# A change to a kernel

A Trainium2 kernel in Tile. Each change is traced through the code before it is run; then its result is given, and at the end why.

## The inputs

From the reference program:

~~~python
D_MODEL = 1024
BATCH = 1
SEQ = 256
DEPTH = 1
CHUNK = 64
Q_BLOCK = 128
SB_HEADS = 8
SB_HEAD_DIM = 64
SB_WIDTH = SB_HEADS * SB_HEAD_DIM
RW_HEADS = 8
RW_HEAD_DIM = 64
RW_WIDTH = RW_HEADS * RW_HEAD_DIM
W_LORA = 64
A_LORA = 64
G_LORA = 128
GN_EPS = RW_HEAD_DIM * 1e-5
N_BRANCH = 2
SB_COLS = 3 * SB_WIDTH
RW_COLS = 3 * RW_WIDTH + W_LORA + A_LORA + G_LORA
GATE_COLS = N_BRANCH * D_MODEL
IN_COLS = SB_COLS + RW_COLS + GATE_COLS
D_FF = ((8 * D_MODEL + 3 * 256 - 1) // (3 * 256)) * 256
RMS_EPS = 1e-6
MEM_LEN = 256
ATT_WIDTH = D_MODEL // 2
HEAD_DIM = 64
N_ATT_HEADS = ATT_WIDTH // HEAD_DIM
CONV_WIDTH = D_MODEL - ATT_WIDTH
CONV_K = 3
DILATED_PATTERNS = ((128, 1), (512, 4), (2048, 16))
N_MEM_HEADS = 4
MEM_HEAD_DIM = D_MODEL // N_MEM_HEADS
D_FF_2 = 4 * D_MODEL
NORM_EPS = 1e-6
NEG_INF = -1e30
IN_COLS_2 = 3 * ATT_WIDTH + 3 * CONV_WIDTH
_drawn_inputs = setup_inputs
def setup_inputs(seed=0):
    out = dict(first_inputs(seed))
    for name, value in second_inputs(seed + 1).items():
        if name != "x":
            out[name + "_2"] = value
    return out
def setup_inputs(seed=0):
    import zlib
    import numpy as np
    out = dict(_drawn_inputs(seed))
    spreads = {}
    factors = {'lnx_b': 4.558,
     'g_mix_2': 6.088,
     'g_attn_out_2': 8.0,
     'g_conv_out_2': 8.0,
     'g_xattn_2': 8.0,
     'g_mem_2': 8.0,
     'g_mlp_2': 7.439,
     'g_final_2': 2.725}
    for name, (base, spread) in spreads.items():
        noise = np.random.default_rng([zlib.crc32(name.encode()), seed]).standard_normal(out[name].shape)
        drawn = base * np.exp(spread * noise) if base else spread * noise
        out[name] = __import__('jax').numpy.asarray(drawn.astype(out[name].dtype))
    for name, factor in factors.items():
        out[name] = (out[name] * factor).astype(out[name].dtype)
    return out
~~~

## The kernel

This version passes the check below. Parts that the changes do not touch are left out, as marked.

~~~python
import math
from contextlib import ExitStack
import concourse.bass as bass
import concourse.tile as tile
from concourse import mybir
from concourse._compat import with_exitstack
F32 = mybir.dt.float32
F32R = mybir.dt.float32r
BF16 = mybir.dt.bfloat16
AF = mybir.ActivationFunctionType
ALU = mybir.AluOpType
AX = mybir.AxisListType
PSUM = bass.MemoryType.PSUM
DRAM = bass.MemoryType.DRAM
P = 128
T = 256
D = 1024
KC = D // P
KS = 4
FFN_FIRST = [("w_ffn_gate", 0), ("w_ffn_up", 0), ("w_ffn_gate", 1), ("w_ffn_up", 1)]
SW = KS * 256
AHEAD = 3
T2 = 4
HD = 64
NH = 8
NP = NH // 2
# ... lines 27 to 31 left out
VECS = [
    ("norm_mix_pre", 8), ("b_gate", 16), ("mu_rw", 14), ("a0", 4), ("k_k", 4), ("k_a", 4),
    ("r_k", 4), ("lnx_w", 4), ("lnx_b", 4), ("norm_mix_post", 8), ("norm_ffn_pre", 8),
    ("norm_ffn_post", 8), ("g_mix_2", 8), ("conv_w_2", 12), ("g_attn_out_2", 4),
    ("g_conv_out_2", 4), ("g_xattn_2", 8), ("g_mem_2", 8), ("g_mlp_2", 8), ("g_final_2", 8),
# ... lines 37 to 55 left out
WEIGHTS = {
    "w_rw": (1024, 1792), "w_sb": (1024, 1536), "w_gate": (1024, 2048), "w_sb_out": (512, 1024),
    "w_rw_out": (512, 1024), "w_o": (1024, 1024), "w_ffn_gate": (1024, FF),
    "w_ffn_up": (1024, FF), "w_ffn_down": (FF, 1024), "w_in_2": (1024, 3072),
    "w_out_2": (1024, 1024), "w_q_mem_2": (1024, 1024), "w_kv_mem_2": (1024, 2048),
    "w_o_mem_2": (1024, 1024), "w_up_2": (1024, 4096), "w_down_2": (4096, 1024),
}
def slabs(rows, cols):
    out, off = [], 0
    for c in range(0, cols, 256):
        for k in range(0, rows // P, KS):
            m = min(KS, rows // P - k)
            out.append((off, k, m, c))
# ... lines 69 to 72 left out
class Net:
    def __init__(self, ctx, tc, io, dbg=None):
        self.tc, self.nc, self.io = tc, tc.nc, io
# ... lines 76 to 79 left out
        pool = lambda name, bufs=1, **k: ctx.enter_context(tc.tile_pool(name=name, bufs=bufs, **k))
        self.keep = pool("keep")
        self.pr = pool("wraw", 3)
        self.ph = pool("whi", 4)
        self.pl = pool("wlo", 4)
        self.cst = self.keep.tile([P, NRES], F32, name="cst")
# ... lines 86 to 94 stand in the diff
        return self.cst[:, o:o + n]
    def load_c(self, pool, name):
        o, w = COFF[name]
        t = pool.tile([P, w], F32, name=name)
        self.nc.scalar.dma_start(t, self.io["cst"][:, o:o + w])
        return t
    def v(self, name, i):
        o = VOFF[name] + i
        return self.vec[:, o:o + 1]
    def dump(self, name, ap):
        if self.dbg is not None:
            self.dbg(self, name, ap)
    def _chain(self, ins):
        if self.last_table is not None:
            self.tc.add_manual_dep(
                ins.ins, self.last_table.name,
                mybir.DependencyInfo(mybir.DependencyClass.NoSync, mybir.DependencyReason.DATA),
                reason="table order")
        self.last_table = ins.ins
    def table(self, name):
        self._chain(self.nc.scalar.preload_act_table_set(name))
    def act(self, out, in_, func, **k):
        self._chain(self.nc.scalar.activation(out, in_, func, **k))
# ... lines 118 to 125 stand in the diff
            name, i = self.queue.pop(0)
            self.ready.append((name, i, self.slab(name, i)))
    def slab(self, name, i):
        nc = self.nc
# ... lines 130 to 132 left out
        hi = self.ph.tile([P, SW], F32R, tag="whi", name="whi")
        lo = self.pl.tile([P, SW], F32R, tag="wlo", name="wlo")
        nc.sync.dma_start(raw[:, :w], self.io[name][off:off + P * w].rearrange("(p n) -> p n", p=P))
        nc.scalar.copy(hi[:, :w], raw[:, :w])
        nc.vector.tensor_sub(lo[:, :w], raw[:, :w], hi[:, :w].bitcast(F32))
# ... lines 138 to 151 stand in the diff
    def bank(self):
        return self.pmm.tile([P, 2, T], F32, tag="mm", name="mm")
    def block(self, ps, name, g, b, xh, xl, tok):
        per = blocks(name)
        self.fetch(AHEAD)
        which, i, (hi, lo, k0, m) = self.ready.pop(0)
        assert (which, i) == (name, g * per + b), (which, i, name, g, b)
        for c in range(2):
            cc = slice(c * P, (c + 1) * P)
            for k in range(m):
                for t, (w, a) in enumerate(((hi, xh), (hi, xl), (lo, xh))):
                    first = b == 0 and c == 0 and k == 0 and t == 0
                    last = b == per - 1 and c == 1 and k == m - 1 and t == 2
                    if tok:
# ... lines 166 to 168 left out
                    self.nc.tensor.matmul(ps[:, c, :], lhsT, rhs, start=first, stop=last,
                                          skip_group_check=True)
    def ax(self, name):
        return self.pax.tile([P, 512], F32, tag="ax", name=name)
    def sx(self, name):
        return self.psx.tile([P, 512], F32, tag="sx", name=name)
    def mm(self, out, lhsT, rhs, start=True, stop=True):
        self.nc.tensor.matmul(out, lhsT, rhs, start=start, stop=stop, skip_group_check=True)
    def split(self, src, hi, lo):
# ... lines 178 to 187 stand in the diff
        if acc is None:
            return sq
# ... lines 190 to 201 stand in the diff
        self.act(r, lg, AF.Exp, scale=-0.5)
        if square is not None:
            self.act(square, lg, AF.Exp, scale=-1.0)
        return r
    def rstd_tok(self, pool, acc, width):
        pr = self.ax("rtok")
        for t in range(2):
            self.mm(pr[:, t:t + 1], acc[:, t * P:(t + 1) * P], self.ones[:, 0:1], start=t == 0)
        rt = pool.tile([P, 2], F32, name="rt")
# ... lines 211 to 225 stand in the diff
        for i, s in enumerate(src):
            h = pool.tile([P, 2, T], F32, tag="t2", name="nh", bufs=T2)
            for j in range(2):
                self.nc.vector.scalar_tensor_tensor(
                    h[:, j, :], s[:, j, :], self.v(gname, 2 * i + j), r, op0=ALU.mult, op1=ALU.mult)
            self.split(h, hi[:, 2 * i:2 * i + 2, :], lo[:, 2 * i:2 * i + 2, :])
def pair(t):
    return t.rearrange("p (o t) -> p o t", o=1).to_broadcast([P, 2, T])
def pairs(t):
    return [t[:, i:i + 2, :] for i in range(0, t.shape[1], 2)]
@with_exitstack
def network(ctx, tc, io, out, dbg=None):
    nc = tc.nc
    n = Net(ctx, tc, io, dbg)
    keep = n.keep
    eps = keep.tile([P, 4], F32, name="eps")
    nc.vector.memset(eps[:, 0:1], EPS)
    nc.vector.memset(eps[:, 1:2], 1.0)
    nc.vector.memset(eps[:, 2:3], GN_EPS)
    nc.vector.memset(eps[:, 3:4], 10.0 * math.log(2.0))
    n.ones = keep.tile([P, P], F32, name="ones")
    nc.vector.memset(n.ones, 1.0)
# ... lines 248 to 254 stand in the diff
    for g in range(2, FF // 256):
        n.plan(("w_ffn_gate", [g]), ("w_ffn_up", [g]))
# ... lines 257 to 265 stand in the diff
    first(n)
    tmp = ctx.enter_context(tc.tile_pool(name="tmp", bufs=1, reuse_waits="tile"))
    n.psum(ctx, mm=4, ax=4)
    res = ctx.enter_context(tc.tile_pool(name="res", bufs=1, reuse_waits="tile"))
    n.x = res.tile([P, KC, T], F32, name="x")
    nc.scalar.dma_start(n.x.rearrange("p c t -> p (c t)"), io["x"])
    with ExitStack() as mid:
        mem = mid.enter_context(tc.tile_pool(name="mem", bufs=1, reuse_waits="tile"))
# ... lines 274 to 295 stand in the diff
        def B(name, *shape):
            return b4.tile([P, *(shape or (NP, T))], F32, tag="b4", name=name)
        xin = [S("x0"), S("x1")]
# ... lines 299 to 305 stand in the diff
        lora, gup = lg[:, 0, :], lg[:, 1, :]
        nc.sync.dma_start(lora, n.io["lora"])
        nc.sync.dma_start(gup, n.io["g_up"])
        wx = S("wx", 2, 512)
# ... lines 310 to 337 stand in the diff
        for h in range(2):
            ps = n.ax("wraw")
            n.mm(ps, xs[0:64, 0, h * P:(h + 1) * P], lora[0:64, :])
# ... lines 341 to 344 left out
        for i in range(2):
            ps = n.ax("apre")
            for c in range(2):
                j = 2 * i + c
                n.mm(ps[:, c * T:(c + 1) * T], lora[64:128, j * P:(j + 1) * P], xs[64:128, 0, :],
                     start=c == 0)
                n.act(aT[:, j, :], ps[:, c * T:(c + 1) * T], AF.Sigmoid, bias=n.v("a0", j))
        n.act(xs[:, 1, :], xs[:, 1, :], AF.Sigmoid)
        gT = S("g")
        for i in range(2):
            ps = n.ax("gpre")
            for c in range(2):
                j = 2 * i + c
                n.mm(ps[:, c * T:(c + 1) * T], gup[:, j * P:(j + 1) * P], xs[:, 1, :], start=c == 0)
            nc.scalar.copy(gT[:, 2 * i:2 * i + 2, :], ps.rearrange("p (c t) -> p c t", c=2))
        n.table("natural_log_exp_and_others")
        lam = -math.exp(-0.5)
        EP = s4.tile([P, 4 * NP, CH + 1], F32, tag="rv", name="EP", bufs=3)
        nc.vector.memset(EP[:, :, 0:1], 1.0)
        EN = S("EN")
        for i in range(2):
            ps = n.ax("cum")
# ... lines 367 to 371 left out
            n.act(EP[:, 8 * i:8 * i + 8, 1:], ps.rearrange("p (c t) -> p c t", t=CH), AF.Exp,
                  scale=lam)
            n.act(EN[:, 2 * i:2 * i + 2, :], ps.rearrange("p (c t) -> p c t", c=2), AF.Exp,
                  scale=-lam)
# ... lines 376 to 379 left out
        DP = one.tile([P, 2, NP, CH], F32, name="DP")
# ... lines 381 to 385 left out
        for j in range(NP):
            nc.scalar.activation(kk[:, j, :], kf[:, j, :], AF.Copy, scale=n.v("k_k", j))
        for i in range(2):
            ps = n.ax("kss")
# ... lines 390 to 394 left out
            n.act(cl, cl, AF.Ln, scale=float(2 ** 20))
            n.act(cl, cl, AF.Exp, scale=-0.5, bias=n.kkb)
# ... lines 397 to 404 left out
        for j in range(NP):
            nc.vector.tensor_scalar(aT[:, j, :], aT[:, j, :], 1.0, n.v("k_a", j),
                                    op0=ALU.subtract, op1=ALU.mult)
        nc.vector.scalar_tensor_tensor(aT, aT, 1.0, kf, op0=ALU.add, op1=ALU.mult)
# ... lines 409 to 417 left out
        for h in range(2):
            for q in range(2):
                ps = n.ax("tr")
# ... lines 421 to 430 left out
        rT, vT = (s4.tile([P, NP, T], F32, tag="rv", name=k, bufs=3) for k in "rv")
# ... lines 432 to 467 left out
        for h in range(2):
            for j in range(NP):
                psn = n.ax("nv")
                for r_ in range(2):
                    rr = slice(64 * r_, 64 * r_ + 64)
                    ar = AR[h][rr, j, :, :].rearrange("p a s -> p (a s)")
                    ps = n.ax("mgnh")
# ... lines 475 to 478 left out
                    nh = tmp.tile([P, 2, P], F32, tag="c1", name="nhm", bufs=3)
                    nc.vector.tensor_mul(nh.rearrange("p a s -> p (a s)"), ps[:, T:], n.c("wmask"))
                    vs = Vt[:, h, j, rr]
                    n.mm(psn[:, rr], nh[:, 0, :], vs, start=r_ == 0)
                    n.mm(psn[rr, P:2 * P], vs, nh[:, 1, :], start=False)
                nc.scalar.copy(RX[h][:, j, 1, :], psn[:, 0:P])
                nc.scalar.copy(Y0[:, j, h * P:(h + 1) * P], psn[:, P:2 * P])
        qs, ks, vs_ = B("qs"), B("ks"), B("vs", 2, 512)
        for g in range(2):
            ps = n.group("w_sb", g, n.xh, n.xl)
            nc.scalar.activation(qs[:, 2 * g:2 * g + 2, :], ps, AF.Copy, scale=HD ** -0.5)
        for g in range(2):
            ps = n.group("w_sb", 2 + g, n.xh, n.xl)
            nc.scalar.copy(ks[:, 2 * g:2 * g + 2, :], ps)
        for g in range(2):
            ps = n.group("w_sb", 4 + g, n.xh, n.xl, tok=True)
# ... lines 495 to 504 left out
        Ti = one.tile([P, 16, 32], F32, name="Ti")
        o, w = COFF["eyeT"]
        nc.scalar.dma_start(Ti.rearrange("p c t -> p (c t)"), n.io["cst"][:, o:o + w])
# ... lines 508 to 526 left out
        nc.scalar.dma_start(sbf, n.io["cst"][:, o:o + w])
        sbm = one.tile([P, 384], BF16, name="sbm")
        nc.scalar.copy(sbm, sbf)
        idb = one.tile([P, P], BF16, name="idb")
        nc.scalar.copy(idb, n.c("ident"))
        sh = b4.tile([P, NP, T], F32R, tag="b4", name="sh")
        sl = b4.tile([P, NP, T], F32R, tag="b4", name="sl")
        for j in range(NP):
            po = n.sx("po")
            for r_ in range(2):
                rr = slice(64 * r_, 64 * r_ + 64)
                pz = n.sx("pz")
# ... lines 539 to 544 left out
                n.act(ab, ab, AF.Exp, scale=-1.0)
                n.act(ab, ab, AF.Ln, bias=n.one)
# ... lines 547 to 550 left out
                n.act(wt, pz[:, :384], AF.Exp)
                hc = slice((2 * j + r_) * 64, (2 * j + r_) * 64 + 64)
                n.mm(po[rr, 0:T], vs_[:, 0, hc], wt[:, 0:T])
                n.mm(po[rr, P:T], vs_[:, 1, hc], wt[:, T:384], start=False)
            of = tmp.tile([P, T], F32, tag="sb1", name="of", bufs=1)
            nc.vector.tensor_copy(of, po[:, :T])
            n.dump(f"o_sb{j}", of)
            n.split(of, sh[:, j, :], sl[:, j, :])
        Sd = [one.tile([P, NP, P], F32, name=f"Sd{c}") for c in range(3)]
        Ac = [one.tile([P, NP, P], F32, name=f"Ac{c}") for c in range(2)]
        for t in (*Sd, *Ac):
            nc.gpsimd.memset(t, 0.0)
        def solve(h):
            X = RX[h]
            for q in range(2):
                px = n.ax("px")
                for i in range(4):
                    u = 4 * q + i
# ... lines 569 to 572 left out
                nc.scalar.copy(x0.rearrange("p i s -> p (i s)"), px)
                py = n.ax("py")
# ... lines 575 to 577 left out
                nc.scalar.copy(y1.rearrange("p i s -> p (i s)"), py)
                for i in range(4):
                    n.mm(px[:, i * P:(i + 1) * P], TT[h][:, 4 * q + i, :], y1[:, i, :], start=False)
                src = px.rearrange("p (j r a s) -> p j r a s", j=2, r=2, a=2)
                for i in range(2):
                    for r_ in range(2):
                        (nc.scalar.copy if r_ else nc.vector.tensor_copy)(
                            X[:, 2 * q + i, :, 64 * r_:64 * r_ + 64], src[:, i, r_])
            pg = n.ax("pg")
            py = n.ax("pgu")
# ... lines 588 to 598 left out
        def state(c, X, prev):
            h, cc = c // 2, slice(CH * (c % 2), CH * (c % 2) + CH)
            if prev is not None:
                pa = n.ax("pa")
                for j in range(NP):
                    n.mm(pa[:, j * P:(j + 1) * P], X[cc, j, 0, :], BK[h][cc, j, 0, :], start=j == 0)
                for r_ in range(2):
                    rr = slice(64 * r_, 64 * r_ + 64)
                    nc.vector.tensor_sub(
                        Ac[c - 1][rr, :, rr], DP[rr, c - 1, :, :],
                        pa[rr, :].rearrange("p (j s) -> p j s", j=NP)[:, :, rr])
            pb = n.ax("pb")
# ... lines 611 to 614 left out
            if prev is not None:
                for j in range(NP):
                    n.mm(pb[:, j * P:(j + 1) * P], Ac[c - 1][:, j, :], prev[:, j, :], start=False)
            for r_ in range(2):
                rr = slice(64 * r_, 64 * r_ + 64)
                (nc.scalar.copy if r_ else nc.vector.tensor_copy)(
                    Sd[c][rr, :, rr], pb[rr, :].rearrange("p (j s) -> p j s", j=NP)[:, :, rr])
            return Sd[c]
        def outputs(h):
            cs = [c for c in (2 * h, 2 * h + 1) if c > 0]
            ps = n.ax("ys")
            w = len(cs) * CH
            tt = slice(cs[0] * CH, (h + 1) * P)
            for j in range(NP):
                for i, c in enumerate(cs):
                    n.mm(ps[:, j * w + i * CH:j * w + (i + 1) * CH], Sd[c - 1][:, j, :],
# ... lines 631 to 636 left out
        outputs(0)
        X1 = solve(1)
        state(2, X1, s2)
# ... lines 640 to 658 stand in the diff
            nc.vector.tensor_mul(o, ps, o)
        n.table("natural_log_exp_and_others")
        yc, gw, gb = S("yc"), S("gw"), S("gb")
        nc.sync.dma_start(flat(gw), park[0])
        nc.sync.dma_start(flat(gb), park[1])
        oh = s4.tile([P, NP, T], F32R, tag="rv", name="oh", bufs=3)
        ol = s4.tile([P, NP, T], F32R, tag="rv", name="ol", bufs=3)
        for i in range(2):
            ii = slice(2 * i, 2 * i + 2)
            ps = n.ax("mean")
            n.mm(ps, n.c("blk"), Y0[:, ii, :])
            yi = yc[:, ii, :]
            nc.vector.scalar_tensor_tensor(yi, ps.rearrange("p (c t) -> p c t", c=2), -1.0 / HD,
                                           Y0[:, ii, :], op0=ALU.mult, op1=ALU.add)
            sq = tmp.tile([P, 2, T], F32, tag="c2", name="ysq", bufs=3)
            nc.scalar.activation(sq, yi, AF.Square)
            pv = n.ax("var")
            n.mm(pv, n.c("blk"), sq)
            lv = tmp.tile([P, 2, T], F32, tag="c2", name="lgv", bufs=3)
            n.act(lv, pv.rearrange("p (c t) -> p c t", c=2), AF.Ln, bias=n.gneps, scale=1.0 / HD)
            n.act(lv, lv, AF.Exp, scale=-0.5)
            nc.vector.tensor_mul(yi, yi, lv)
            nc.vector.tensor_mul(yi, yi, gw[:, ii, :])
# ... lines 682 to 726 stand in the diff
            nc.vector.tensor_mul(s, pg, r)
            n.act(s, s, AF.Silu)
            pu = banks[2 * g + 1] if g < 2 else n.group("w_ffn_up", g, n.xh, n.xl)
            m = tmp.tile([P, 2, T], F32, tag="t2", name="m", bufs=T2)
            nc.vector.tensor_mul(m, pu, r)
# ... lines 732 to 738 stand in the diff
    m = mem.tile([P, KC, T], F32, tag="f", name="mraw")
    nc.scalar.dma_start(m.rearrange("p c t -> p (c t)"), n.io["mem"])
    mh = mem.tile([P, KC, T], F32R, name="memh")
# ... lines 742 to 767 stand in the diff
        for g in range(2):
            nc.vector.tensor_mul(k[:, 2 * g:2 * g + 2, :], banks[2 + g], r)
        for g in range(2):
            ps = n.group("w_in_2", 4 + g, n.xh, n.xl, tok=True)
            for t in range(2):
                nc.scalar.activation(v[:, t, g * 256:(g + 1) * 256], ps[:, t, :], AF.Copy,
                                     scale=rt[:, t:t + 1])
        at = pool.tile([P, NP, T], F32, name="at")
        dil = n.load_c(pool, "dil").rearrange("p (h s) -> p h s", h=2)
        for j in range(NP):
            po = n.ax("po")
            for r_ in range(2):
                rr = slice(64 * r_, 64 * r_ + 64)
                pz = n.ax("pz")
# ... lines 782 to 786 left out
                for h, cols in enumerate((slice(0, P), slice(P, P + T))):
# ... lines 788 to 790 left out
                    n.act(w[:, cols], sc[:, cols], AF.Exp, scale=-1.0, bias=st[:, h:h + 1],
                          accum_out=st[:, 2 + h:3 + h])
                nc.vector.reciprocal(st[:, 4:6], st[:, 2:4])
                for h, cols in enumerate((slice(0, P), slice(P, P + T))):
                    nc.vector.tensor_scalar(w[:, cols], w[:, cols], st[:, 4 + h:5 + h], None,
                                            op0=ALU.mult)
                pt = n.ax("pt")
# ... lines 798 to 801 left out
                nc.scalar.copy(wt, pt[:, :384])
                hc = slice((2 * j + r_) * 64, (2 * j + r_) * 64 + 64)
                n.mm(po[rr, 0:T], v[:, 0, hc], wt[:, 0:T])
# ... lines 805 to 810 stand in the diff
        cv = pool.tile([P, NP, T], F32, name="cv")
        nc.vector.memset(u[:, :, 0:2], 0.0)
        for g in range(2):
            ps = n.group("w_in_2", 6 + g, n.xh, n.xl)
            nc.vector.tensor_mul(bg[:, 2 * g:2 * g + 2, :], ps, r)
        for g in range(2):
            ps = n.group("w_in_2", 8 + g, n.xh, n.xl)
            nc.vector.tensor_mul(cg[:, 2 * g:2 * g + 2, :], ps, pair(r2))
        for g in range(2):
            gg = slice(2 * g, 2 * g + 2)
# ... lines 821 to 857 stand in the diff
                    n.mm(pz[:, t * T:(t + 1) * T], q[:, c, t * P:(t + 1) * P], kT[:, 2 * h + c, :],
                         start=t == 0 and c == 0)
            st = tmp.tile([P, 8], F32, tag="st", name="st", bufs=4)
            w = tmp.tile([P, 2, T], F32, tag="t2", name="w", bufs=T2)
            nc.vector.tensor_reduce(st[:, 0:2], pz.rearrange("p (t s) -> p t s", t=2), axis=AX.X,
                                    op=ALU.min)
            nc.vector.tensor_mul(st[:, 0:2], st[:, 0:2], rt)
            for t in range(2):
                n.act(w[:, t, :], pz[:, t * T:(t + 1) * T], AF.Exp, scale=rn[:, t:t + 1],
                      bias=st[:, t:t + 1],
                      accum_out=st[:, 2 + t:3 + t])
            nc.vector.reciprocal(st[:, 4:6], st[:, 2:4])
            for t in range(2):
                nc.vector.tensor_scalar(w[:, t, :], w[:, t, :], st[:, 4 + t:5 + t], None,
                                        op0=ALU.mult)
            pt = n.ax("pt")
# ... lines 874 to 877 left out
            wt = tmp.tile([P, 2, T], F32, tag="t2", name="wt", bufs=T2)
            nc.scalar.copy(wt.rearrange("p s t -> p (s t)"), pt)
            po = n.ax("po")
            for c in range(2):
                for s in range(2):
                    n.mm(po[:, c * T:(c + 1) * T], vm[:, s, h * 256 + c * P:h * 256 + (c + 1) * P],
                         wt[:, s, :], start=c == 0 and s == 0)
# ... lines 885 to 906 stand in the diff
            nc.scalar.activation(a, ps, AF.Relu)
            m = tmp.tile([P, 2, T], F32, tag="t2", name="m", bufs=T2)
            nc.vector.scalar_tensor_tensor(m, ps, 0.0, a, op0=ALU.max, op1=ALU.mult)
            n.split(m, ah[:, 2 * g:2 * g + 2, :], al[:, 2 * g:2 * g + 2, :])
        r2 = pair(r2)
        y = pool.tile([P, KC, T], F32, name="y")
        acc = None
        for g in range(4):
            gg = slice(2 * g, 2 * g + 2)
            ps = n.group("w_down_2", g, ah, al)
# ... lines 917 to 927 stand in the diff
            (nc.sync if i % 4 else nc.scalar).dma_start(o[:, i:i + 2, :], y[:, i:i + 2, :])
def constants():
    import numpy as np
# ... lines 931 to 956 left out
def arrays_of(inputs):
# ... lines 958 to 960 left out
    fm = lambda t: np.ascontiguousarray(t[0].T.reshape(KC, P, T).transpose(1, 0, 2).reshape(P, KC * T))
    a["x"] = fm(g["x"])
    a["mem"] = fm(g["mem_2"])
    mu = g["mu_rw"].reshape(-1)
    lo = slice(1536, 1792)
    order = lambda t: np.concatenate([t[..., lo], t[..., 512:1024], t[..., 0:512], t[..., 1024:1536]], -1)
    vecs = dict(g)
    vecs["mu_rw"] = order(mu)
    a["vec"] = np.ascontiguousarray(np.concatenate([vecs[k].reshape(c, P).T for k, c in VECS], 1))
# ... lines 970 to 974 left out
    mats = {
        "w_sb": w[:, :1536], "w_rw": order(w[:, 1536:3328]), "w_gate": w[:, 3328:],
    }
    for k in WEIGHTS:
        m = mats.get(k)
        if m is None:
            m = g[k] if g[k].ndim == 2 else g[k][0]
        parts = []
        for _, k0, r, c0 in slabs(*WEIGHTS[k]):
            s = m[k0 * P:(k0 + r) * P, c0:c0 + 256]
            parts.append(s.reshape(r, P, 256).transpose(1, 0, 2).reshape(-1))
        a[k] = np.concatenate(parts)
    return a
def kernel(**inputs):
# ... lines 989 to 992 left out
    arrays, io = {}, {}
    for name, a in arrays_of(inputs).items():
        arrays[f"in_{name}"] = a
        io[name] = nc.dram_tensor(f"in_{name}", a.shape, mybir.dt.from_np(a.dtype), kind="ExternalInput").ap()
    out = nc.dram_tensor("out_0", (D, T), F32, kind="ExternalOutput").ap()
    with tile.TileContext(nc) as tc:
        network(tc, io, out)
    r = run_bass_kernel_spmd(nc, [arrays], core_ids=[0])
    return np.ascontiguousarray(r.results[0]["out_0"].T).reshape(1, T, D)
~~~

## The check

Each version is built for the chip and then run in the instruction-level simulator with its race detector on. The run must end, and the outputs must be finite and agree with the reference within bounds. A version can fail by a data race, a semaphore race, a deadlock, NaN or inf, wrong values, a read of memory that it has not written, or a refusal by the build. The simulator fills memory that was never written with NaN and refuses most reads of bytes that still belong to an earlier tile. Tile gives a tile its slot at its first write; tiles of one tag take their slots in the order in which the code first writes them, while other ready work may be reordered; a deadlock over slots is found when the kernel is built. The race detector takes semaphore waits and drains, with what follows from them, as order. Queue order serves between TensorE's matmuls and transposes, except in the row-tile case below; on another engine it does not order a compute instruction's write after an earlier compute instruction's read, whatever the distance. It also counts as data races, when nothing orders them, two engines on one PSUM bank and 32-partition quadrant, reads included; two matmuls from different row tiles of one tiling mode into one bank and quadrant; and two Pool instructions in which different Q7 cores both read or both write the same 16 partitions, the cores being counted from each operand's start partition. A wait on an engine's compute instruction covers its earlier compute instructions. Most reads of SBUF or PSUM bytes last written under another tensor's name are refused, padding included.

## Change 1, to the kernel above

~~~diff
--- before.py
+++ after.py
@@ -86,9 +86,11 @@
         self.vec = self.keep.tile([P, NVEC], F32, name="vec")
         self.xh = self.keep.tile([P, KC, T], F32R, name="xh")
         self.xl = self.keep.tile([P, KC, T], F32R, name="xl")
+        self.zh = self.keep.tile([P, KC, T], F32R, name="zh")
+        self.zl = self.keep.tile([P, KC, T], F32R, name="zl")
     def psum(self, ctx, **bufs):
         for k, b in bufs.items():
-            p = ctx.enter_context(self.tc.tile_pool(name=k, bufs=b, space=PSUM, reuse_waits="tile"))
+            p = ctx.enter_context(self.tc.tile_pool(name=f"{k}{b}", bufs=b, space=PSUM, reuse_waits="tile"))
             setattr(self, "p" + k, p)
     def c(self, name):
         o, n = COFF[name]
@@ -118,8 +120,10 @@
     def plan(self, *items):
         for name, groups in items:
             self.queue += [(name, g * blocks(name) + b) for g in groups for b in range(blocks(name))]
-    def plan_together(self, *groups):
+    def plan_together(self, *groups, then=()):
         for b in range(blocks(groups[0][0])):
+            if b == 1:
+                self.plan(*then)
             self.queue += [(name, g * blocks(name) + b) for name, g in groups]
     def fetch(self, ahead):
         while self.queue and len(self.ready) < ahead:
@@ -138,14 +142,16 @@
         h3 = hi[:, :w].rearrange("p (k c) -> p k c", k=m)
         l3 = lo[:, :w].rearrange("p (k c) -> p k c", k=m)
         return h3, l3, k0, m
-    def group(self, name, g, xh, xl, tok=False):
-        ps = self.bank()
+    def group(self, name, g, xh, xl, tok=False, ps=None):
+        ps = self.bank() if ps is None else ps
         for b in range(blocks(name)):
             self.block(ps, name, g, b, xh, xl, tok)
         return ps
-    def together(self, groups, xh, xl):
+    def together(self, groups, xh, xl, between=None):
         banks = [self.bank() for _ in groups]
         for b in range(blocks(groups[0][0])):
+            if b == 1 and between is not None:
+                between()
             for ps, (name, g) in zip(banks, groups):
                 self.block(ps, name, g, b, xh, xl, False)
         return banks
@@ -178,10 +184,7 @@
         self.nc.scalar.copy(hi, src)
         self.nc.vector.tensor_sub(lo, src, hi.bitcast(F32))
     def rstd(self, pool, src, width, tag):
-        acc = None
-        for s in src:
-            acc = self.sumsq(pool, s, acc)
-        return self.rstd_of(pool, acc, width, tag)
+        return self.rstd_sum(pool, [self.squares(pool, src)], width, tag)
     def sumsq(self, pool, s, acc):
         sq = pool.tile([P, 2, T], F32, tag="t2", name="sq", bufs=T2)
         self.nc.scalar.activation(sq, s, AF.Square)
@@ -190,12 +193,10 @@
         a2 = pool.tile([P, 2, T], F32, tag="t2", name="sqa", bufs=T2)
         self.nc.vector.tensor_add(a2, acc, sq)
         return a2
-    def rstd_of(self, pool, acc, width, tag):
-        self.nc.vector.tensor_add(acc[:, 0, :], acc[:, 0, :], acc[:, 1, :])
-        return self.rstd_sum(pool, acc[:, 0, :], width, tag)
-    def rstd_sum(self, pool, acc, width, tag, square=None):
+    def rstd_sum(self, pool, parts, width, tag, square=None):
         ps = self.ax("ssum")
-        self.mm(ps[:, :T], self.ones, acc)
+        for i, p in enumerate(parts):
+            self.mm(ps[:, :T], self.ones, p, start=i == 0)
         lg = pool.tile([P, T], F32, tag="t1", name="lg", bufs=1)
         r = pool.tile([P, T], F32, tag=tag, name=tag)
         self.act(lg, ps[:, :T], AF.Ln, bias=self.eps, scale=1.0 / width)
@@ -211,15 +212,22 @@
         self.act(rt, pr[:, 0:2], AF.Ln, bias=self.eps, scale=1.0 / width)
         self.act(rt, rt, AF.Exp, scale=-0.5)
         return rt
-    def scaled(self, pool, src, gname, hi, lo):
+    def scaled(self, src, gname, hi, lo, first=0):
+        for i, s in enumerate(src, first):
+            for j in range(2):
+                k, g = 2 * i + j, self.v(gname, 2 * i + j)
+                self.nc.scalar.activation(hi[:, k, :], s[:, j, :], AF.Copy, scale=g)
+                self.nc.vector.scalar_tensor_tensor(lo[:, k, :], s[:, j, :], g, hi[:, k, :].bitcast(F32),
+                                                    op0=ALU.mult, op1=ALU.subtract)
+    def squares(self, pool, src):
         acc = None
-        for i, s in enumerate(src):
-            h = pool.tile([P, 2, T], F32, tag="t2", name="nh", bufs=T2)
-            for j in range(2):
-                self.nc.scalar.activation(h[:, j, :], s[:, j, :], AF.Copy, scale=self.v(gname, 2 * i + j))
-            self.split(h, hi[:, 2 * i:2 * i + 2, :], lo[:, 2 * i:2 * i + 2, :])
         for s in src:
             acc = self.sumsq(pool, s, acc)
+        return self.folded(acc)
+    def halves(self, pool, s):
+        sq = self.sumsq(pool, s, None)
+        return [sq[:, 0, :], sq[:, 1, :]]
+    def folded(self, acc):
         self.nc.vector.tensor_add(acc[:, 0, :], acc[:, 0, :], acc[:, 1, :])
         return acc[:, 0, :]
     def normed(self, pool, src, r, gname, hi, lo):
@@ -248,7 +256,8 @@
     n.eps, n.one, n.gneps, n.kkb = (eps[:, i:i + 1] for i in range(4))
     four = lambda name: [(name, g) for g in range(4)]
     n.plan(("w_rw", range(7)), ("w_sb", range(6)), ("w_gate", range(4)), ("w_sb_out", range(4)),
-           ("w_gate", range(4, 8)), ("w_rw_out", range(4)))
+           ("w_gate", range(4, 6)), ("w_rw_out", [0]), ("w_gate", [6]), ("w_rw_out", [1]),
+           ("w_gate", [7]), ("w_rw_out", [2, 3]))
     n.plan_together(*four("w_o"))
     n.plan(("w_kv_mem_2", range(2)))
     n.plan_together(*FFN_FIRST)
@@ -257,9 +266,9 @@
     n.plan(("w_ffn_down", range(4)), ("w_kv_mem_2", range(2, 4)))
     n.plan_together(*four("w_in_2"))
     n.plan(("w_in_2", range(4, 12)))
-    n.plan_together(*four("w_out_2"))
+    n.plan_together(*four("w_out_2"), then=[("w_kv_mem_2", [4])])
     n.plan_together(*four("w_q_mem_2"))
-    n.plan(("w_kv_mem_2", range(4, 8)))
+    n.plan(("w_kv_mem_2", range(5, 8)))
     n.plan_together(*four("w_o_mem_2"))
     n.plan_together(*four("w_up_2"))
     n.plan(("w_up_2", range(4, 16)), ("w_down_2", range(4)))
@@ -274,22 +283,24 @@
         kT = mem.tile([P, KC, T], F32, name="kT")
         vm = mem.tile([P, 2, D], F32, name="vm")
         kv = memory(n, mem, tmp, kT, vm)
-        branch_add(n, tmp, mem, "w_o", n.xh, n.xl, "norm_mix_post", True)
+        branch_add(n, tmp, mem, "w_o", n.zh, n.zl, "norm_mix_post", lambda: kv(0),
+                   "norm_ffn_pre", True)
         n.dump("x1", n.x.rearrange("p j c -> p (j c)"))
-        kv(0, 1)
-        ffn(n, tmp)
-        kv(2, 3)
-        hybrid(n, tmp)
+        kv(1)
+        ffn(n, tmp, lambda: kv(2))
+        kv(3)
+        hybrid(n, tmp, kv)
         cross(n, tmp, kT, vm, kv)
     mlp(n, tmp, out)
 def first(n):
     nc, tc = n.nc, n.tc
     with ExitStack() as ctx:
         tmp = ctx.enter_context(tc.tile_pool(name="tmp1", bufs=1))
-        n.psum(ctx, mm=2, ax=3, sx=3)
+        n.psum(ctx, mm=2, ax=3)
+        sb = ExitStack()
+        n.psum(sb, sx=3)
         one = ctx.enter_context(tc.tile_pool(name="one", bufs=1))
         s4 = ctx.enter_context(tc.tile_pool(name="s4", bufs=14))
-        b4 = ctx.enter_context(tc.tile_pool(name="b4", bufs=7))
         dr = ctx.enter_context(tc.tile_pool(name="dr", bufs=1, space=DRAM))
         def S(name, *shape):
             return s4.tile([P, *(shape or (NP, T))], F32, tag="s4", name=name)
@@ -299,7 +310,15 @@
         for i in range(4):
             nc.sync.dma_start(xin[i // 2][:, 2 * (i % 2):2 * (i % 2) + 2, :].rearrange("p c t -> p (c t)"),
                               n.io["x"][:, i * 512:(i + 1) * 512])
-        nc.sync.dma_start(n.vec, n.io["vec"])
+        nc.scalar.dma_start(n.vec, n.io["vec"])
+        n.table("natural_log_exp_and_others")
+        xp = pairs(xin[0]) + pairs(xin[1])
+        start = ExitStack()
+        xg = start.enter_context(tc.tile_pool(name="xg", bufs=1))
+        gh = xg.tile([P, KC, T], F32R, name="gh")
+        gl = xg.tile([P, KC, T], F32R, name="gl")
+        n.scaled(xp, "norm_mix_pre", gh, gl)
+        r = n.rstd(tmp, xp, D, "rs")
         n.fetch(AHEAD)
         nc.sync.dma_start(n.cst, n.io["cst"][:, :NRES])
         lg = S("lg", 2, 512)
@@ -310,28 +329,36 @@
         w0b = wx[:, 0, :]
         nc.sync.dma_start(w0b, n.io["w0"].rearrange("(o f) -> o f", o=1).to_broadcast([P, 512]))
         xs = wx[:, 1, :].rearrange("p (c t) -> p c t", c=2)
-        n.table("natural_log_exp_and_others")
-        xp = pairs(xin[0]) + pairs(xin[1])
-        r = n.rstd(tmp, xp, D, "rs")
-        n.normed(tmp, xp, r, "norm_mix_pre", n.xh, n.xl)
         omu = one.tile([P, 14], F32, name="omu")
         o = VOFF["mu_rw"]
         nc.vector.tensor_scalar(omu, n.vec[:, o:o + 14], -1.0, 1.0, op0=ALU.mult, op1=ALU.add)
         pad = [one.tile([P, 2, T + 1], F32, name=f"pad{i}") for i in range(2)]
         for t in pad:
             nc.vector.memset(t[:, :, 0:1], 0.0)
-        def shifted(g, dst, d0):
-            ps = n.group("w_rw", g, n.xh, n.xl)
+        def shifted(g, dst, d0, scale=None):
+            if scale is None:
+                ps = n.group("w_rw", g, n.xh, n.xl)
+            else:
+                ps = n.group("w_rw", g, gh, gl)
             t = pad[g % 2]
             for c in range(2):
-                nc.scalar.activation(dst[:, d0 + c, :], ps[:, c, :], AF.Copy,
-                                     scale=omu[:, 2 * g + c:2 * g + c + 1])
-                nc.scalar.activation(t[:, c, 1:], ps[:, c, :], AF.Copy, scale=n.v("mu_rw", 2 * g + c))
+                a, b = omu[:, 2 * g + c:2 * g + c + 1], n.v("mu_rw", 2 * g + c)
+                if scale is None:
+                    nc.scalar.activation(dst[:, d0 + c, :], ps[:, c, :], AF.Copy, scale=a)
+                    nc.scalar.activation(t[:, c, 1:], ps[:, c, :], AF.Copy, scale=b)
+                else:
+                    nc.vector.scalar_tensor_tensor(dst[:, d0 + c, :], ps[:, c, :], a, scale,
+                                                   op0=ALU.mult, op1=ALU.mult)
+                    nc.vector.scalar_tensor_tensor(t[:, c, 1:], ps[:, c, :], b, scale,
+                                                   op0=ALU.mult, op1=ALU.mult)
             nc.vector.tensor_add(dst[:, d0:d0 + 2, :], dst[:, d0:d0 + 2, :], t[:, :, 0:T])
-        shifted(0, xs, 0)
+        shifted(0, xs, 0, r)
         kf = S("k")
-        shifted(1, kf, 0)
-        shifted(2, kf, 2)
+        shifted(1, kf, 0, r)
+        n.normed(tmp, xp, r, "norm_mix_pre", n.xh, n.xl)
+        shifted(2, kf, 2, r)
+        start.close()
+        b4 = ctx.enter_context(tc.tile_pool(name="b4", bufs=7))
         n.table("sigmoid_and_others")
         n.act(xs[0:64, 0, :], xs[0:64, 0, :], AF.Tanh)
         sg = S("sg", 2, 512)
@@ -640,19 +667,23 @@
         outputs(1)
         n.dump("Y", Y0.rearrange("p j c -> p (j c)"))
         gr = [None] * 4
-        def gates(i):
-            gr[i] = B(f"gate{i}")
-            for g in range(2):
-                ps = n.group("w_gate", 2 * i + g, n.xh, n.xl)
-                nc.scalar.copy(gr[i][:, 2 * g:2 * g + 2, :], ps)
-        def sig(i):
-            for c in range(NP):
+        def gate(g):
+            i, h = g // 2, 2 * (g % 2)
+            if h == 0:
+                gr[i] = B(f"gate{i}")
+            ps = n.group("w_gate", g, n.xh, n.xl)
+            nc.scalar.copy(gr[i][:, h:h + 2, :], ps)
+        def sig(g):
+            i, h = g // 2, 2 * (g % 2)
+            for c in (h, h + 1):
                 n.act(gr[i][:, c, :], gr[i][:, c, :], AF.Sigmoid, bias=n.v("b_gate", NP * i + c))
-        gates(0)
-        gates(1)
+        for g in range(4):
+            gate(g)
         n.table("sigmoid_and_others")
-        sig(0)
-        sig(1)
+        for g in range(4):
+            sig(g)
+        sb.close()
+        n.psum(ctx, mm=3)
         for g in range(4):
             ps = n.group("w_sb_out", g, sh, sl)
             o = gr[g // 2][:, 2 * (g % 2):2 * (g % 2) + 2, :]
@@ -682,45 +713,53 @@
             nc.vector.tensor_add(yi, yi, gb[:, ii, :])
             n.split(yi, oh[:, ii, :], ol[:, ii, :])
         n.dump("o_rw", yc.rearrange("p j c -> p (j c)"))
-        gates(2)
-        gates(3)
-        n.table("sigmoid_and_others")
-        sig(2)
-        sig(3)
-        n.table("natural_log_exp_and_others")
-        for g in range(4):
+        def merge(g):
             ps = n.group("w_rw_out", g, oh, ol)
             gg = slice(2 * (g % 2), 2 * (g % 2) + 2)
             t = tmp.tile([P, 2, T], F32, tag="t2", name="mt", bufs=T2)
             nc.vector.tensor_mul(t, ps, gr[2 + g // 2][:, gg, :])
             nc.vector.tensor_add(t, t, gr[g // 2][:, gg, :])
-            n.split(t, n.xh[:, 2 * g:2 * g + 2, :], n.xl[:, 2 * g:2 * g + 2, :])
-def branch_add(n, tmp, pool, w, hi, lo, gname, side=False):
+            n.split(t, n.zh[:, 2 * g:2 * g + 2, :], n.zl[:, 2 * g:2 * g + 2, :])
+        n.table("sigmoid_and_others")
+        for g in (4, 5, 6, 7):
+            gate(g)
+            sig(g)
+            if g > 4:
+                merge(g - 5)
+        merge(3)
+        n.table("natural_log_exp_and_others")
+def branch_add(n, tmp, pool, w, hi, lo, gname, filler, after, side=False):
     nc = n.nc
     f = pool.tile([P, KC, T], F32, tag="f", name="f")
     acc = None
     banks = n.together([(w, g) for g in range(4)], hi, lo) if side else None
     for g in range(4):
         ps = banks[g] if side else n.group(w, g, hi, lo)
-        acc = n.sumsq(tmp, ps, acc)
+        if g < 3:
+            acc = n.sumsq(tmp, ps, acc)
+        else:
+            parts = [n.folded(acc)] + n.halves(tmp, ps)
         for c in range(2):
             nc.scalar.activation(f[:, 2 * g + c, :], ps[:, c, :], AF.Copy, scale=n.v(gname, 2 * g + c))
-    r = pair(n.rstd_of(tmp, acc, D, "rs"))
-    for i in range(0, KC, 2):
-        nc.vector.tensor_mul(f[:, i:i + 2, :], f[:, i:i + 2, :], r)
-        nc.vector.tensor_add(n.x[:, i:i + 2, :], n.x[:, i:i + 2, :], f[:, i:i + 2, :])
-def plain_add(n, tmp, w, hi, lo):
-    for g, ps in enumerate(n.together([(w, g) for g in range(4)], hi, lo)):
+    r = pair(n.rstd_sum(tmp, parts, D, "rs"))
+    filler()
+    for i, (a, b) in enumerate(zip(pairs(f), pairs(n.x))):
+        nc.vector.tensor_mul(a, a, r)
+        nc.vector.tensor_add(b, b, a)
+        n.scaled([b], after, n.xh, n.xl, i)
+def plain_add(n, w, hi, lo, between=None):
+    for g, ps in enumerate(n.together([(w, g) for g in range(4)], hi, lo, between)):
         n.nc.vector.tensor_add(n.x[:, 2 * g:2 * g + 2, :], ps, n.x[:, 2 * g:2 * g + 2, :])
-def ffn(n, tmp):
+def ffn(n, tmp, filler):
     nc, tc = n.nc, n.tc
     with tc.tile_pool(name="ffn", bufs=1, reuse_waits="tile") as pool:
-        acc = n.scaled(tmp, pairs(n.x), "norm_ffn_pre", n.xh, n.xl)
-        r = pair(n.rstd_sum(tmp, acc, D, "rs"))
+        rs = []
+        banks = n.together(FFN_FIRST, n.xh, n.xl, lambda: rs.append(
+            pair(n.rstd_sum(tmp, [n.squares(tmp, pairs(n.x))], D, "rs"))))
+        r = rs[0]
         n.table("silu_and_others")
         fh = pool.tile([P, FF // P, T], F32R, name="fh")
         fl = pool.tile([P, FF // P, T], F32R, name="fl")
-        banks = n.together(FFN_FIRST, n.xh, n.xl)
         for g in range(FF // 256):
             pg = banks[2 * g] if g < 2 else n.group("w_ffn_gate", g, n.xh, n.xl)
             s = tmp.tile([P, 2, T], F32, tag="t2", name="s", bufs=T2)
@@ -732,7 +771,7 @@
             nc.vector.tensor_mul(m, m, s)
             n.split(m, fh[:, 2 * g:2 * g + 2, :], fl[:, 2 * g:2 * g + 2, :])
         n.table("natural_log_exp_and_others")
-        branch_add(n, tmp, pool, "w_ffn_down", fh, fl, "norm_ffn_post")
+        branch_add(n, tmp, pool, "w_ffn_down", fh, fl, "norm_ffn_post", filler, "g_mix_2")
     n.dump("x2", n.x.rearrange("p j c -> p (j c)"))
 def memory(n, mem, tmp, kT, vm):
     nc = n.nc
@@ -742,26 +781,28 @@
     ml = mem.tile([P, KC, T], F32R, name="meml")
     r = n.rstd(tmp, pairs(m), D, "rs")
     n.normed(tmp, pairs(m), r, "g_mem_2", mh, ml)
-    def kv(*groups):
-        for g in groups:
-            ps = n.group("w_kv_mem_2", g, mh, ml, tok=g >= 4)
-            if g < 4:
-                nc.scalar.copy(kT[:, 2 * g:2 * g + 2, :], ps)
-            else:
-                nc.scalar.copy(vm[:, :, (g - 4) * 256:(g - 3) * 256], ps)
+    def kv(g, ps=None):
+        ps = n.group("w_kv_mem_2", g, mh, ml, tok=g >= 4, ps=ps)
+        if g < 4:
+            nc.scalar.copy(kT[:, 2 * g:2 * g + 2, :], ps)
+        else:
+            nc.scalar.copy(vm[:, :, (g - 4) * 256:(g - 3) * 256], ps)
     return kv
-def hybrid(n, tmp):
+def hybrid(n, tmp, kv):
     nc, tc = n.nc, n.tc
     with ExitStack() as ctx:
         pool = ctx.enter_context(tc.tile_pool(name="hyb", bufs=1, reuse_waits="tile"))
-        acc = n.scaled(tmp, pairs(n.x), "g_mix_2", n.xh, n.xl)
         r2 = pool.tile([P, T], F32, name="r2")
-        r = pair(n.rstd_sum(pool, acc, D, "rm", r2))
-        rt = n.rstd_tok(pool, acc, D)
+        rs = []
+        def norms():
+            acc = n.squares(tmp, pairs(n.x))
+            rs.append(pair(n.rstd_sum(pool, [acc], D, "rm", r2)))
+            rs.append(n.rstd_tok(pool, acc, D))
+        banks = n.together([("w_in_2", g) for g in range(4)], n.xh, n.xl, norms)
+        r, rt = rs
         q = pool.tile([P, NP, T], F32, name="q2")
         k = pool.tile([P, NP, T], F32, name="k2")
         v = pool.tile([P, 2, 512], F32, name="v2")
-        banks = n.together([("w_in_2", g) for g in range(4)], n.xh, n.xl)
         for g in range(2):
             nc.vector.scalar_tensor_tensor(q[:, 2 * g:2 * g + 2, :], banks[g], -1.0 / math.sqrt(HD), r,
                                            op0=ALU.mult, op1=ALU.mult)
@@ -805,6 +846,9 @@
                 n.mm(po[rr, P:T], v[:, 1, hc], wt[:, T:384], start=False)
             nc.vector.tensor_copy(at[:, j, :], po[:, :T])
         n.dump("attn", at.rearrange("p j c -> p (j c)"))
+        yh, yl = n.zh, n.zl
+        ra = n.rstd(tmp, pairs(at), 512, "ra")
+        n.normed(tmp, pairs(at), ra, "g_attn_out_2", yh, yl)
         bg = pool.tile([P, NP, T], F32, name="bg")
         cg = pool.tile([P, NP, T], F32, name="cg")
         u = pool.tile([P, NP, T + 2], F32, name="u")
@@ -821,37 +865,37 @@
             ps = n.group("w_in_2", 10 + g, n.xh, n.xl)
             nc.vector.tensor_mul(u[:, gg, 2:], ps, cg[:, gg, :])
             for j in (2 * g, 2 * g + 1):
-                nc.vector.tensor_scalar(cv[:, j, :], u[:, j, 0:T], n.v("conv_w_2", j), None,
-                                        op0=ALU.mult)
+                nc.scalar.activation(cv[:, j, :], u[:, j, 0:T], AF.Copy, scale=n.v("conv_w_2", j))
                 for tap in (1, 2):
                     nc.vector.scalar_tensor_tensor(
                         cv[:, j, :], u[:, j, tap:tap + T], n.v("conv_w_2", 4 * tap + j), cv[:, j, :],
                         op0=ALU.mult, op1=ALU.add)
             nc.vector.tensor_mul(cv[:, gg, :], cv[:, gg, :], bg[:, gg, :])
         n.dump("conv", cv.rearrange("p j c -> p (j c)"))
-        yh = pool.tile([P, KC, T], F32R, name="yh")
-        yl = pool.tile([P, KC, T], F32R, name="yl")
-        ra = n.rstd(tmp, pairs(at), 512, "ra")
-        n.normed(tmp, pairs(at), ra, "g_attn_out_2", yh, yl)
-        rc = n.rstd(tmp, pairs(cv), 512, "rs")
-        n.normed(tmp, pairs(cv), rc, "g_conv_out_2", yh[:, NP:, :], yl[:, NP:, :])
-        plain_add(n, tmp, "w_out_2", yh, yl)
+        def conv_norm():
+            rc = n.rstd(tmp, pairs(cv), 512, "rs")
+            kv(4, n.ax("kv").rearrange("p (c t) -> p c t", c=2))
+            n.normed(tmp, pairs(cv), rc, "g_conv_out_2", yh[:, NP:, :], yl[:, NP:, :])
+        plain_add(n, "w_out_2", yh, yl, conv_norm)
     n.dump("x3", n.x.rearrange("p j c -> p (j c)"))
 def cross(n, tmp, kT, vm, kv):
     nc, tc = n.nc, n.tc
     with ExitStack() as ctx:
         pool = ctx.enter_context(tc.tile_pool(name="xat", bufs=1, reuse_waits="tile"))
-        acc = n.scaled(tmp, pairs(n.x), "g_xattn_2", n.xh, n.xl)
-        rt = n.rstd_tok(pool, acc, D)
+        n.scaled(pairs(n.x), "g_xattn_2", n.xh, n.xl)
+        rs = []
+        banks = n.together([("w_q_mem_2", h) for h in range(4)], n.xh, n.xl, lambda: rs.append(
+            n.rstd_tok(pool, n.squares(tmp, pairs(n.x)), D)))
+        rt, = rs
         rn = pool.tile([P, 2], F32, name="rn")
         nc.vector.tensor_scalar(rn, rt, -1.0, None, op0=ALU.mult)
         oh = pool.tile([P, KC, T], F32R, name="xoh")
         ol = pool.tile([P, KC, T], F32R, name="xol")
-        banks = n.together([("w_q_mem_2", h) for h in range(4)], n.xh, n.xl)
         for h in range(4):
             q = pool.tile([P, 2, T], F32, tag="xq", name="xq", bufs=4)
             nc.scalar.activation(q, banks[h], AF.Copy, scale=-1.0 / 16.0)
-            kv(4 + h)
+            if h:
+                kv(4 + h)
             pz = n.ax("pz")
             for t in range(2):
                 for c in range(2):
@@ -885,22 +929,23 @@
             of = tmp.tile([P, 2, T], F32, tag="t2", name="of", bufs=T2)
             nc.vector.tensor_copy(of.rearrange("p c t -> p (c t)"), po)
             n.split(of, oh[:, 2 * h:2 * h + 2, :], ol[:, 2 * h:2 * h + 2, :])
-        plain_add(n, tmp, "w_o_mem_2", oh, ol)
+        plain_add(n, "w_o_mem_2", oh, ol)
     n.dump("x4", n.x.rearrange("p j c -> p (j c)"))
 def mlp(n, tmp, out):
     nc, tc = n.nc, n.tc
     with ExitStack() as ctx:
         pool = ctx.enter_context(tc.tile_pool(name="mlp", bufs=1, reuse_waits="tile"))
-        acc = n.scaled(tmp, pairs(n.x), "g_mlp_2", n.xh, n.xl)
-        ps = n.ax("ssum")
-        n.mm(ps[:, :T], n.ones, acc)
-        lg = tmp.tile([P, T], F32, tag="t1", name="lg", bufs=1)
+        n.scaled(pairs(n.x), "g_mlp_2", n.xh, n.xl)
         r2 = pool.tile([P, T], F32, name="r2")
-        n.act(lg, ps[:, :T], AF.Ln, bias=n.eps, scale=1.0 / D)
-        n.act(r2, lg, AF.Exp, scale=-1.0)
+        def norm():
+            ps = n.ax("ssum")
+            n.mm(ps[:, :T], n.ones, n.squares(tmp, pairs(n.x)))
+            lg = tmp.tile([P, T], F32, tag="t1", name="lg", bufs=1)
+            n.act(lg, ps[:, :T], AF.Ln, bias=n.eps, scale=1.0 / D)
+            n.act(r2, lg, AF.Exp, scale=-1.0)
+        banks = n.together([("w_up_2", g) for g in range(4)], n.xh, n.xl, norm)
         ah = pool.tile([P, 32, T], F32R, name="ah")
         al = pool.tile([P, 32, T], F32R, name="al")
-        banks = n.together([("w_up_2", g) for g in range(4)], n.xh, n.xl)
         for g in range(16):
             ps = banks[g] if g < 4 else n.group("w_up_2", g, n.xh, n.xl)
             a = tmp.tile([P, 2, T], F32, tag="t2", name="a", bufs=T2)
@@ -917,11 +962,14 @@
             t = tmp.tile([P, 2, T], F32, tag="t2", name="dn", bufs=T2)
             nc.vector.tensor_mul(t, ps, r2)
             nc.vector.tensor_add(t, t, n.x[:, gg, :])
-            acc = n.sumsq(tmp, t, acc)
+            if g < 3:
+                acc = n.sumsq(tmp, t, acc)
+            else:
+                parts = [n.folded(acc)] + n.halves(tmp, t)
             for c in range(2):
                 nc.scalar.activation(y[:, 2 * g + c, :], t[:, c, :], AF.Copy,
                                      scale=n.v("g_final_2", 2 * g + c))
-        r = pair(n.rstd_of(tmp, acc, D, "rs"))
+        r = pair(n.rstd_sum(tmp, parts, D, "rs"))
         o = out.rearrange("(c p) t -> p c t", p=P)
         for i in range(0, KC, 2):
             nc.vector.tensor_mul(y[:, i:i + 2, :], y[:, i:i + 2, :], r)
~~~

### Trace

1. Hunks in order.
- `keep` gains `zh`, `zl` (8 KiB per partition each). PSUM pools are renamed by size.
- `plan_together(then=)`, `group(ps=)` and `together(between=)` are new.
- `rstd_sum` takes a list of parts. `scaled`, `squares`, `halves` and `folded` are rewritten.
- The plan order changes for `w_gate`/`w_rw_out` and for `w_kv_mem_2` group 4.
- In `first`, `sx` gets its own stack, `xg` (`gh`, `gl`) lives before `b4`, and `shifted` takes a scale.
- Gates run singly, `mm=3` replaces `sx`, and `merge` writes `zh`/`zl`.
- `branch_add`, `ffn`, `hybrid`, `cross` and `mlp` scale before the norm and compute it between block rounds.

2. Does consumption match the queue, given the assert in `block`?
- Late `first`: the plan holds gates 4 and 5, rw_out 0, gate 6, rw_out 1, gate 7, rw_out 2 and 3. The loop does gate(4), gate(5), merge(0), gate(6), merge(1), gate(7), merge(2), then merge(3). Equal.
- `w_o` together, then `kv(0)` as filler and `kv(1)`, then `FFN_FIRST`. Equal.
- After `w_ffn_down` come `kv(2)` as filler and `kv(3)`. Equal.
- `w_out_2` has 1024/128/4 = 2 blocks. Block 0 of four groups goes in, then kv 4 (`b == 1: self.plan(*then)`), then block 1. `together` calls `between()` at `b == 1`, and `conv_norm` calls `kv(4, ...)`. Equal.
- `cross` skips kv at h=0 and uses 5, 6, 7, as `range(5, 8)` plans.

3. Does block 0 of `w_out_2` read unwritten halves of `yh`? Block 0 has k0=0, m=4, so chunks 0..3. These are written by `n.normed(tmp, pairs(at), ra, "g_attn_out_2", yh, yl)` with two pairs. Chunks 4..7 are written in `conv_norm` before block 1 is traced. `zh` was last read by `w_o`, long before, and Tile records that write-after-read.

4. PSUM banks. In `first`, 2+3+3 = 8. `sb.close()` frees three, and `n.psum(ctx, mm=3)` takes three, again 8. `sx` is used for `po` and `pz` only in the printed code, all before the close; `solve`, `state` and `outputs` use `ax`. Later 4+4 = 8. In `conv_norm`, all four `mm` banks are open, so kv through `bank()` would have to wait until one of them is released. The call passes `n.ax("kv").rearrange(...)`, which has the [P, 2, T] shape `block` indexes. The other `between` bodies use `ax` only. In `branch_add`, `filler()` comes after all four banks have had their reads written down, so its bank can be released.

5. Slots of `t2` (4). `squares` makes sq0, sq1, a, sq2, a', sq3, a''. When the fifth is first written, sq0 has had its last read in the add. For `parts` in `branch_add`: `folded(acc)` keeps the fifth alive and `halves` makes the sixth, which takes a freed slot. Both are read by the three matmuls of `rstd_sum`. `ffn`'s `r` holds tag `rs` (one buffer) until the last `m`; the next `rs` write is in `branch_add` after that. In `hybrid`, `acc` stays for `rstd_tok`, with no `t2` write between. No cycle.

6. Accumulation in `rstd_sum`: `start=i == 0` on the first part, then an add onto the same 256 columns of one bank. The Trainium skill's PSUM page says a matmul without the clearing flag adds where the bit is set; the first matmul set those columns. The sum of folded a' and both halves of the last square is the full sum.

7. Arithmetic of the early groups. `gh + gl` equals x·g. The factor r is per token, a column of the output, so `ps * a * scale` is the normed projection times (1-mu). `pad` holds `ps * b * r` at offset 1, added as columns 0..T-1, so each token carries its own r. Column 0 is zeroed by memset. Operands: `ps` is the only PSUM tensor, `r` is in SBUF with shape [P, T], and `a`, `b` are [P,1]. Legal for VectorE. `scaled` gives `s*g - hi`, the right remainder.

8. First reads. `n.vec` is now loaded on the scalar queue before `scaled` reads it. The loads of `xin` precede `xp`. The table preload precedes the Ln and Exp of `rstd`. `omu` is written before `shifted`. `gh` is last read in `shifted(2, kf, 2, r)`, then `start.close()`; `b4` opens over it, with Tile's dependencies covering the readers. `xin` stays until `normed`, traced before it. The `xg` close is last-in-first-out among SBUF pools.

9. Tables. Sigmoids in the gate loop run under `sigmoid_and_others`, with only copies from `merge`. In `ffn` the Ln/Exp of the lambda are chained before `silu_and_others`. `cross` and `mlp` norms run under the log/exp set. `scaled` uses Copy only, which the skill's ScalarE page lists as filler in every set.

10. `r2` in `mlp`: `norm` is called inside `together`, before `r2 = pair(r2)` rebinds it, so it writes the tile. In `hybrid`, `r, rt = rs` follows two appends. In `cross`, `rt, = rs` follows one. `cv` is fully written by ScalarE per j before the taps add to it.

11. Space in `first`. Printed bytes per partition:
- weight pools 45056 (taking `raw` as [P, SW] F32)
- xh..zl 32768
- vec and ones about 1160
- s4 with `rv` 69824
- b4 28672
- printed tmp1 tags about 20480
- printed `one` tiles about 19584

That is near 217500, before `cst` and unseen tiles. The usual limit is about 208 KiB; the full partition is 229376. Is the DMA scratch reserved here? No printed DMA goes out on the GpSimd queue, but the line that creates `nc`, and hence its scratch size, is left out. With the scratch the total does not fit; without it about 11800 bytes remain for the rest. This stays open and is the main risk. Putting `gh`/`gl` under `b4` shows that room was budgeted, not that it suffices.

12. Weighing. Queue order, banks, slots, first reads, tables and arithmetic all close. The riskiest new access is the write of `yh` chunks 4..7 between two rounds of `w_out_2`, closed by `if b == 1 and between is not None: between()`. If the version fails, the first fault would be a refusal at build over SBUF space. The forecast is a pass, held with moderate confidence.

Verdict before the run: it passes the check (chance of passing: 64 in 100).

### Result

The version was refused by the build.

~~~text
ValueError: Not enough space for pool "xg" with 16 kb per partition, max_allocated=0 in MemoryType.SB. There was 13.65625 kb per partition left
  Pool allocated at kernel.py:317
  line 1047, in kernel: network(tc, io, out)
~~~

## Trying a fix

Step 11 left this open. `gh` and `gl` are the 16 KiB of "xg"; 13.65625 KiB was left because `zh` and `zl` hold 16 KiB in `keep`. `b4`, 28 KiB, would not fit either, so shrinking `xg` alone fails: the repair must free `zh`/`zl`.

~~~diff
--- before.py
+++ after.py
@@ -87,6 +87,4 @@
         self.xh = self.keep.tile([P, KC, T], F32R, name="xh")
         self.xl = self.keep.tile([P, KC, T], F32R, name="xl")
-        self.zh = self.keep.tile([P, KC, T], F32R, name="zh")
-        self.zl = self.keep.tile([P, KC, T], F32R, name="zl")
     def psum(self, ctx, **bufs):
         for k, b in bufs.items():
@@ -284,5 +282,5 @@
         vm = mem.tile([P, 2, D], F32, name="vm")
         kv = memory(n, mem, tmp, kT, vm)
-        branch_add(n, tmp, mem, "w_o", n.zh, n.zl, "norm_mix_post", lambda: kv(0),
+        branch_add(n, tmp, mem, "w_o", n.xh, n.xl, "norm_mix_post", lambda: kv(0),
                    "norm_ffn_pre", True)
         n.dump("x1", n.x.rearrange("p j c -> p (j c)"))
@@ -719,6 +717,6 @@
             t = tmp.tile([P, 2, T], F32, tag="t2", name="mt", bufs=T2)
             nc.vector.tensor_mul(t, ps, gr[2 + g // 2][:, gg, :])
-            nc.vector.tensor_add(t, t, gr[g // 2][:, gg, :])
-            n.split(t, n.zh[:, 2 * g:2 * g + 2, :], n.zl[:, 2 * g:2 * g + 2, :])
+            o = gr[g // 2][:, gg, :]
+            nc.vector.tensor_add(o, t, o)
         n.table("sigmoid_and_others")
         for g in (4, 5, 6, 7):
@@ -728,4 +726,7 @@
                 merge(g - 5)
         merge(3)
+        for g in range(4):
+            n.split(gr[g // 2][:, 2 * (g % 2):2 * (g % 2) + 2, :],
+                    n.xh[:, 2 * g:2 * g + 2, :], n.xl[:, 2 * g:2 * g + 2, :])
         n.table("natural_log_exp_and_others")
 def branch_add(n, tmp, pool, w, hi, lo, gname, filler, after, side=False):
@@ -847,5 +848,6 @@
             nc.vector.tensor_copy(at[:, j, :], po[:, :T])
         n.dump("attn", at.rearrange("p j c -> p (j c)"))
-        yh, yl = n.zh, n.zl
+        yh = pool.tile([P, KC, T], F32R, name="yh")
+        yl = pool.tile([P, KC, T], F32R, name="yl")
         ra = n.rstd(tmp, pairs(at), 512, "ra")
         n.normed(tmp, pairs(at), ra, "g_attn_out_2", yh, yl)
~~~

Without `zh`/`zl`, 29.65625 KiB is left: enough for `xg` at 16 and, after its close, `b4` at 28. Merged sums stay in `gr`; `n.xh` and `n.xl` are overwritten only after gate 7 has read them. `hyb` regains the `yh`/`yl` that it held before. Gate and merge order is unchanged, so the queue still matches. The remaining risk is a fault hidden behind the refusal, such as the mid-function pool closes; a pass is likely. Chance of passing: 77 in 100.

The patched version passed the check.

The patched version passed: the refusal is gone, and the pool closes inside `first` built and ran in the simulator; it was not run on a chip. The patch cures the fault, since the demand in `keep` falls by `zh` and `zl`. It gives up splitting each merged group inside its `merge`: all four splits now follow `merge(3)`. No hunk was tested alone. "The repair must free `zh`/`zl`" is too strict: by the message's figure, 14.34375 KiB freed in any pool open at that point would let both `xg` and later `b4` fit. No other place needs mending.

## Why change 1 failed

The build's message gives the rule: a pool must fit in what the open pools leave, and `keep` stays open for the whole kernel. Before the change, the merged groups were split straight into `n.xh` and `n.xl`, so nothing extra stayed beside `b4`. By the arithmetic of the try, `b4` then had 1.65625 KiB to spare; that small slack let the earlier kernel build.

On a chip. The build refuses this version, so no program exists and nothing reaches a chip.

The trace in hindsight. Step 11 went wrong in its judgement. It summed the printed tiles to about 217500 bytes, over the roughly 208 KiB that it named as the usual limit, then left the matter open, and step 12 forecast a pass. The sum recounts correctly and exceeds, by about 4.5 KB, the roughly 208 KiB that the Trainium skill's SBUF page gives as usable after the descriptor scratch. The forecast of a pass needed that scratch to be absent, and the lack of a printed DMA on the GpSimd queue is too little support for that. The message does not print the whole size, so it does not settle whether the scratch was reserved.

"Putting `gh`/`gl` under `b4` shows that room was budgeted" read intent as evidence, though step 11 added that it does not show the room suffices. The order relieves only the overlap of `xg` with `b4`; it does nothing for what `keep` gained. Step 12 did name the build refusal as the first fault if one came, but ranked it below a pass. Step 11 also never took the sum at the point where `xg` opens, where the build stopped. There the printed tiles, with `xg` in place of `b4`, come to about 205200 bytes, under about 208 KiB, so that the build stops at `xg` already rests on tiles in left-out lines.

The patched version's pass shows no second fault in what the patch kept; the accesses to `zh` and `zl` were taken out. Step 1 is also loose, without bearing on the result: `branch_add` computes its norm after all its block rounds, not between them, and `squares`, `halves` and `folded` are new, not rewritten.

To carry over. When a change adds tiles to a pool that stays open through a nearly full phase, or opens another pool there, add up SBUF at each pool opening, and take a printed total above about 208 KiB on trn2 as a forecast of refusal.
